# A change to a kernel

A Trainium2 kernel in Tile. Each change is traced through the code before it is run; then its result is given, and at the end why.

## The inputs

From the reference program:

~~~python
D_MODEL = 1024
BATCH = 1
SEQ = 512
DEPTH = 2
N_MIXERS = 2
EXPAND = 2
D_INNER = EXPAND * D_MODEL
M_HEADS = 4
M_HEAD_DIM = D_INNER // M_HEADS
CONV_WIDTH = 4
G_HEADS = 4
G_KEY_DIM = D_INNER // 2
G_KEY_HEAD = G_KEY_DIM // G_HEADS
G_VAL_HEAD = D_INNER // G_HEADS
G_GATE_RANK = 16
G_GATE_TAU = 16.0
G_IN_WIDTH = 2 * G_KEY_DIM + 2 * D_INNER + G_GATE_RANK
CHUNK = 64
NORM_EPS = 1e-6
N_MLSTM_LAYERS = (DEPTH + 1) // 2
N_GLA_LAYERS = DEPTH // 2
kernel_name = 'hybrid_mlstm_gla_sandwich'
_drawn_inputs = setup_inputs
def setup_inputs(seed: int = 0) -> dict:
    key = jax.random.key(seed)
    ks = jax.random.split(key, 24)
    nA, nB, E, D = N_MLSTM_LAYERS, N_GLA_LAYERS, D_INNER, D_MODEL
    def nrm(k, shape, scale=1.0):
        return jax.random.normal(k, shape, jnp.float32) * scale
    f_bias = jnp.linspace(3.0, 6.0, M_HEADS, dtype=jnp.float32)[None, :] + nrm(ks[10], (nA, M_HEADS), 0.1)
    i_bias = nrm(ks[11], (nA, M_HEADS), 0.1)
    return {
        'x': nrm(ks[0], (BATCH, SEQ, D)),
        'pre_norm_w': 1.0 + nrm(ks[1], (DEPTH, D), 0.02),
        'post_norm_w': 1.0 + nrm(ks[2], (DEPTH, D), 0.02),
        'm_w_in': nrm(ks[3], (nA, D, 2 * E), D ** -0.5),
        'm_conv_w': nrm(ks[4], (nA, CONV_WIDTH, E), CONV_WIDTH ** -0.5),
        'm_conv_b': nrm(ks[5], (nA, E), 0.02),
        'm_wq': nrm(ks[6], (nA, M_HEADS, M_HEAD_DIM, M_HEAD_DIM), M_HEAD_DIM ** -0.5),
        'm_wk': nrm(ks[7], (nA, M_HEADS, M_HEAD_DIM, M_HEAD_DIM), M_HEAD_DIM ** -0.5),
        'm_wv': nrm(ks[8], (nA, M_HEADS, M_HEAD_DIM, M_HEAD_DIM), M_HEAD_DIM ** -0.5),
        'm_w_gate': nrm(ks[9], (nA, 3 * E, 2 * M_HEADS), 0.1 * (3 * E) ** -0.5),
        'm_b_gate': jnp.concatenate([i_bias, f_bias], axis=-1),
        'm_norm_w': 1.0 + nrm(ks[12], (nA, E), 0.02),
        'm_skip': 1.0 + nrm(ks[13], (nA, E), 0.02),
        'm_w_out': nrm(ks[14], (nA, E, D), E ** -0.5),
        'g_w_in': nrm(ks[15], (nB, D, G_IN_WIDTH), D ** -0.5),
        'g_w_gate_up': nrm(ks[16], (nB, G_GATE_RANK, G_KEY_DIM), G_GATE_RANK ** -0.5),
        'g_b_gate': nrm(ks[17], (nB, G_KEY_DIM), 0.1),
        'g_norm_w': 1.0 + nrm(ks[18], (nB, E), 0.02),
        'g_w_out': nrm(ks[19], (nB, E, D), E ** -0.5),
    }
def setup_inputs(seed=0):
    import zlib
    import numpy as np
    out = dict(_drawn_inputs(seed))
    spreads = {}
    factors = {}
    for name, (base, spread) in spreads.items():
        noise = np.random.default_rng([zlib.crc32(name.encode()), seed]).standard_normal(out[name].shape)
        drawn = base * np.exp(spread * noise) if base else spread * noise
        out[name] = __import__('jax').numpy.asarray(drawn.astype(out[name].dtype))
    for name, factor in factors.items():
        out[name] = (out[name] * factor).astype(out[name].dtype)
    return out
~~~

## The kernel

This version passes the check below. Parts that the changes do not touch are left out, as marked.

~~~python
from contextlib import ExitStack
import numpy as np
import concourse.bass as bass
import concourse.tile as tile
from concourse import mybir
from concourse._compat import with_exitstack
F32 = mybir.dt.float32
F32R = mybir.dt.float32r
I32 = mybir.dt.int32
AF = mybir.ActivationFunctionType
ALU = mybir.AluOpType
AX = mybir.AxisListType
P = 128
T = 512
D = 1024
E = 2048
KD = D // P
KE = E // P
NH = 4
HT = 4
EPS = 1e-6
NEG = -1.0e30
OFF = [0, 512, 896, 1152]
WID = [512, 384, 256, 128]
SW = 1280
PV_PRE = 0
PV_POST = 16
PV_CW = 32
PV_CB = 96
PV_MNW = 112
PV_SKIP = 128
PV_GB = 144
PV_GNW = 152
PV_BI = 168
PV_BF = 169
NPV = 170
MAX_HALF = 32.0
NT2 = 63
LA = 2
def exact_scores(nc, A, G, qraw, kraw, sq, masks, tmps, pss, mm, lvl_masks):
    for i in range(2):
        nc.sync.dma_start(masks[i], lvl_masks[i])
# ... lines 43 to 45 left out
        for lv, half in enumerate([256, 128, 64, 32, 16, 8, 4, 2, 1, 0]):
# ... lines 47 to 80 left out
def tile_mlstm_gla(ctx, tc, xT, pvec, cst, wg, wvT, w_min, w_qk, w_v, w_mout,
                   w_gqk, w_gr, w_gu, w_gv, w_gz, w_gout, lvl_masks, outT):
    nc = tc.nc
    cp = ctx.enter_context(tc.tile_pool(name="cp", bufs=1))
    wp = ctx.enter_context(tc.tile_pool(name="wp", bufs=3))
    tp = ctx.enter_context(tc.tile_pool(name="tp", bufs=1))
    dp = ctx.enter_context(tc.tile_pool(name="dp", bufs=1, space=bass.MemoryType.DRAM))
    pp = ctx.enter_context(tc.tile_pool(name="pp", bufs=1, space=bass.MemoryType.PSUM))
    ctx.enter_context(tc.manual_schedule(engines={mybir.EngineType.PE, mybir.EngineType.Activation,
                                                  mybir.EngineType.DVE}))
    def t2(name, dt=F32):
        return tp.tile([P, T], dt, tag="t2", bufs=NT2, name=name)
    def t2s(name, n, dt=F32):
        return [t2(f"{name}{i}", dt) for i in range(n)]
    def t5(name, dt=F32):
        return tp.tile([P, SW], dt, tag="t5", bufs=7, name=name)
    def psum(name):
        return pp.tile([P, T], F32, tag="ps", bufs=8, name=name)
    def mm(out, lhsT, rhs, start, stop):
        nc.tensor.matmul(out, lhsT=lhsT, rhs=rhs, start=start, stop=stop)
    HALF = [slice(0, T // 2), slice(T // 2, T)]
    FULL = slice(0, T)
    table = [None]
    def use(name):
        if table[0] != name:
            nc.scalar.preload_act_table_set(name)
            table[0] = name
    LNEXP, SILU = "natural_log_exp_and_others", "silu_and_others"
    def split(hi, lo, src):
        nc.scalar.copy(hi, src)
        nc.vector.tensor_sub(lo, src, hi.bitcast(F32))
    jobs, laters, steps = [], [], []
    def job(fn, *srcs, n=1):
        jobs.append((fn, srcs, n))
    def later(k, fn):
        laters.append([k, fn])
    def load_raw(src):
        raw = wp.tile([P, 1024], F32, tag="raw", name="raw")
        nc.sync.dma_start(raw, src)
        return raw
    def split_chunk(raw, kind):
        if kind == "ring":
            hi = wp.tile([P, 1024], F32R, tag="whi", name="whi")
            lo = wp.tile([P, 1024], F32R, tag="wlo", name="wlo")
        else:
            hi, lo = t5("khi", F32R)[:, 0:1024], t5("klo", F32R)[:, 0:1024]
        split(hi, lo, raw)
        return hi, lo
    def run_jobs():
        srcs = [x for _, ss, _ in jobs for x in ss]
        raws, ready, used = [], [], 0
        for fn, ss, n in jobs:
            used += len(ss)
            while len(ready) < min(used + LA, len(srcs)):
                while len(raws) < min(len(ready) + 3, len(srcs)):
                    raws.append(load_raw(srcs[len(raws)][0]))
                i = len(ready)
                ready.append(split_chunk(raws[i], srcs[i][1]))
            due = [x for x in laters if x[0] <= 1]
            for x in laters:
                x[0] -= 1
            for x in due:
                laters.remove(x)
                x[1]()
            for _ in range(n):
                if steps:
                    steps.pop(0)()
            fn(*ready[used - len(ss):used])
        assert not steps and not laters
        jobs.clear()
    ring = lambda ap: (ap, "ring")
    keep = lambda ap: (ap, "keep")
    use(SILU)
    xt = t2s("x", KD)
    pv = cp.tile([P, NPV], F32, name="pv")
    nc.sync.dma_start(xt[0], xT[0:P])
    nc.sync.dma_start(pv, pvec)
    def col(i, rows=P):
        return pv[0:rows, i:i + 1]
    raw0 = []
    for k in range(1, KD):
        nc.sync.dma_start(xt[k], xT[k * P:(k + 1) * P])
        if k in (1, 5):
            raw0.append(load_raw(w_min[len(raw0)]))
    cs = cp.tile([P, 4 * P + 20], F32, name="cs")
    nc.scalar.dma_start(cs, cst)
# ... lines 167 to 169 left out
    csr = cp.tile([P, 3 * P + 20], F32R, name="csr")
# ... lines 171 to 174 left out
    epst = cp.tile([P, 1], F32, name="epst")
    nc.vector.memset(epst, EPS)
    def rstd_of(acc, n, sl=FULL):
        ps = psum("ssq")[:, sl]
        mm(ps, ones_f, acc[:, sl], True, True)
        rs = t2("rs")
        use(LNEXP)
        nc.scalar.activation(rs[:, sl], ps, AF.Ln, bias=epst, scale=1.0 / n)
        nc.scalar.activation(rs[:, sl], rs[:, sl], AF.Exp, scale=-0.5)
        return rs
    def add_square(acc, src, sl=FULL):
        sq = t2("sq")
        nc.scalar.square(sq[:, sl], src)
        if acc is None:
            return sq
        nc.vector.tensor_add(acc[:, sl], acc[:, sl], sq[:, sl])
        return acc
    def proj(ps, chunk, rhi, rlo, start=True, stop=True, sl=FULL):
        whi, wlo = chunk
        n = len(rhi)
        for k in range(n):
            w = slice(k * P, (k + 1) * P)
            mm(ps, whi[:, w], rhi[k][:, sl], start and k == 0, False)
            mm(ps, whi[:, w], rlo[k][:, sl], False, False)
            mm(ps, wlo[:, w], rhi[k][:, sl], False, stop and k == n - 1)
    def natural(pss, chunk, base, lhi, llo, total):
        whi, wlo = chunk
        for kk in range(2):
            k = base + kk
            w = slice(kk * T, (kk + 1) * T)
            for st in range(4):
                tb = slice(st * P, (st + 1) * P)
                mm(pss[st], lhi[k][:, tb], whi[:, w], k == 0, False)
                mm(pss[st], lhi[k][:, tb], wlo[:, w], False, False)
                mm(pss[st], llo[k][:, tb], whi[:, w], False, k == total - 1)
    ghi, glo = t2s("ghi", KD, F32R), t2s("glo", KD, F32R)
    first = []
    fps = [psum(f"u0{i}") for i in range(2)]
    def first_mm(i, k):
        (whi, wlo), ps = first[i], fps[i]
        w = slice(k * P, (k + 1) * P)
        mm(ps, whi[:, w], ghi[k], k == 0, False)
        mm(ps, whi[:, w], glo[k], False, False)
        mm(ps, wlo[:, w], ghi[k], False, k == KD - 1)
    accx = None
    for k in range(KD):
        nc.scalar.activation(ghi[k], xt[k], AF.Identity, scale=col(PV_PRE + k))
        nc.vector.scalar_tensor_tensor(glo[k], xt[k], col(PV_PRE + k), ghi[k].bitcast(F32),
                                       op0=ALU.mult, op1=ALU.subtract)
        if k in (1, 5):
            first.append(split_chunk(raw0[len(first)], "ring"))
        if k >= 1:
            for kk in ([0, 1] if k == 1 else [k]):
                first_mm(0, kk)
        if k >= 5:
            for kk in (range(6) if k == 5 else [k]):
                first_mm(1, kk)
    for k in range(KD):
        accx = add_square(accx, xt[k])
    nc.vector.tensor_copy(csr[:, 0:3 * P], cs[:, 0:3 * P])
    nc.vector.tensor_copy(csr[:, 3 * P:], cs[:, 4 * P:])
# ... lines 236 to 238 left out
    nc.scalar.dma_start(wgs, wg)
    hhi, hlo = t2s("hhi", KD, F32R), t2s("hlo", KD, F32R)
    uc_d = dp.tile([KE, P, T], F32, name="uc_d")
    gacc = psum("gacc")
    gcount = [0]
    def gate_add(w, hi, lo):
        for r in (hi, lo):
            mm(gacc[0:16, :], w, r, gcount[0] == 0, gcount[0] == 95)
            gcount[0] += 1
    A = [None] * NH
    V = [None] * NH
    st = {}
    uh, ul, ch, cl, q, kq = ({} for _ in range(6))
    def u_evac(n, src):
        uh[n], ul[n] = t2("uhi", F32R), t2("ulo", F32R)
        split(uh[n], ul[n], src)
        c = t2("conv")
        nc.scalar.activation(c, src, AF.Identity, bias=col(PV_CB + n), scale=col(PV_CW + 48 + n))
# ... lines 257 to 259 left out
        def act():
            uc = t2("uc")
            use(SILU)
            nc.scalar.activation(uc, c, AF.Silu)
            nc.sync.dma_start(uc_d[n], uc)
            ch[n], cl[n] = t2("chi", F32R), t2("clo", F32R)
            split(ch[n], cl[n], uc)
        later(1, act)
    def u_scaled(n, ps):
        u = t2("u32")
        nc.vector.tensor_mul(u, ps, st["rsx"])
        u_evac(n, u)
    def h_step(k):
        hf = t2("hf")
        nc.vector.scalar_tensor_tensor(hf, xt[k], col(PV_PRE + k), st["rsx"], op0=ALU.mult, op1=ALU.mult)
        split(hhi[k], hlo[k], hf)
    def u_job(n):
        def run(chunk):
            ps = psum("u")
            if n < 4:
                proj(ps, chunk, ghi, glo)
                if n == 2:
                    st["rsx"] = rstd_of(accx, D)
                    for i in range(2):
                        u_scaled(i, fps[i])
                u_scaled(n, ps)
                if n == 3:
                    steps.extend([lambda k=k: h_step(k) for k in range(KD)])
            else:
                proj(ps, chunk, hhi, hlo)
                u_evac(n, ps)
        job(run, ring(w_min[n]))
    def load_fold(h):
        st["wvt", h] = t2s("wvt", 4)
        for et in range(4):
            nc.sync.dma_start(st["wvt", h][et], wvT[h, et])
    def fold(h):
        ps = psum("gf")[:, 0:32].rearrange("p (a b) -> p a b", b=8)
        wt = st["wvt", h]
        for kt in range(4):
            for et in range(4):
                mm(ps[:, kt, :], wt[et][:, kt * P:(kt + 1) * P], wgs[:, 32 + 4 * h + et, :], et == 0, et == 3)
        o = wur[:, 4 * h:4 * h + 4, :]
        nc.scalar.copy(o[:, :, 0:8], ps)
        nc.vector.tensor_sub(o[:, :, 8:16], ps, o[:, :, 0:8].bitcast(F32))
        if h == 0:
            nc.scalar.copy(wgr[:, :, 0:8], wgs[:, 0:32, :])
            nc.vector.tensor_sub(wgr[:, :, 8:16], wgs[:, 0:32, :], wgr[:, :, 0:8].bitcast(F32))
    def v_evac(h, pss):
        V[h] = t2s(f"V{h}", 4)
        for i in range(4):
            vs = tp.tile([P, 1], F32, tag="vs", bufs=4, name="vs")
            vr = t2("vr")
            nc.scalar.activation(vr, pss[i], AF.Copy, accum_out=vs)
            vm = tp.tile([P, 1], F32, tag="vm", bufs=4, name="vm")
            nc.vector.tensor_scalar_mul(vm, vs, -1.0 / T)
            nc.vector.tensor_scalar_add(V[h][i], vr, vm)
    def v_job(h, c):
        def run(chunk):
            if c == 0:
                st["v"] = [psum("v") for _ in range(4)]
            pss = st["v"]
            natural(pss, chunk, 2 * c, [uh[4 * h + i] for i in range(4)], [ul[4 * h + i] for i in range(4)], 4)
            if c == 1:
                for i in range(4):
                    gate_add(wur[:, 4 * h + i, :], uh[4 * h + i], ul[4 * h + i])
                later(2 if h else 1, lambda: v_evac(h, pss))
        job(run, ring(w_v[2 * h + c]))
    def qk_job(h, which, c):
        d = (q, kq)[which]
        def run(chunk):
            whi, wlo = chunk
            for e in range(2):
                n = 4 * h + 2 * c + e
                ps = psum("qk")
                for k in range(4):
                    w = slice(k * 256 + e * P, k * 256 + (e + 1) * P)
                    mm(ps, whi[:, w], ch[4 * h + k], k == 0, False)
                    mm(ps, whi[:, w], cl[4 * h + k], False, False)
                    mm(ps, wlo[:, w], ch[4 * h + k], False, k == 3)
                d[n] = t2("qkh", F32R), t2("qkl", F32R)
                split(*d[n], ps)
            def gates():
                for e in range(2):
                    n = 4 * h + 2 * c + e
                    gate_add(wgr[:, 16 * which + n, :], *d[n])
            later(2, gates)
        job(run, ring(w_qk[which, 2 * h + c]))
    def score(h):
        A[h] = t5(f"A{h}")
        for sb in range(4):
            ps = psum("sc")
            ts = slice(sb * P, T)
            sl = slice(sb * P, (sb + 1) * P)
            o = ps[:, 0:WID[sb]]
            for i in range(4):
                n = 4 * h + i
                mm(o, kq[n][0][:, sl], q[n][0][:, ts], i == 0, False)
                mm(o, kq[n][0][:, sl], q[n][1][:, ts], False, False)
                mm(o, kq[n][1][:, sl], q[n][0][:, ts], False, i == 3)
            nc.scalar.mul(A[h][:, OFF[sb]:OFF[sb] + WID[sb]], o, float(T) ** -0.5)
    zs = [None] * KE
    znext = [0]
    def z_job(n=1):
        i = znext[0]
        znext[0] += 1
        def run(chunk):
            ps = psum("z")
            proj(ps, chunk, hhi, hlo)
            def act():
                zs[i] = t2(f"z{i}")
                use(SILU)
                nc.scalar.activation(zs[i], ps, AF.Silu)
            later(1, act)
        job(run, ring(w_min[16 + i]), n=n)
    for h in range(NH):
        for i in range(4):
            if 4 * h + i >= 2:
                u_job(4 * h + i)
            if i == 2:
                job(lambda h=h: load_fold(h), n=0)
        job(lambda h=h: fold(h))
        for c in range(2):
            v_job(h, c)
        if h:
            job(lambda h=h: score(h - 1))
        for which in range(2):
# ... lines 387 to 389 left out
    br = tp.tile([P, T], F32R, tag="br", name="br")
    ac = cp.tile([P, 4 * R16], F32, name="ac")
    g = {}
    def rows(name):
        g[name] = t2(name)[0:R16, :]
        return g[name]
    def gates1():
        nc.vector.memset(br.bitcast(F32), 0.0)
        nc.vector.memset(rows("zr"), 0.0)
        nc.scalar.copy(rows("gs"), gacc[0:16, :])
    def gates2():
        ips, fps = psum("ips"), psum("fps")
# ... lines 402 to 420 left out
    def gates3():
        nc.scalar.copy(br[0:16, :], g["bb"])
        nc.scalar.copy(br[64:80, :], g["mrow"])
        nc.vector.tensor_sub(br[32:48, :], g["bb"], br[0:16, :].bitcast(F32))
        nc.vector.tensor_sub(br[96:112, :], g["mrow"], br[64:80, :].bitcast(F32))
        aps = psum("aps")
        for sb in range(4):
            nc.tensor.transpose(aps[:, sb * R16:(sb + 1) * R16], g["ar"][:, sb * P:(sb + 1) * P],
                                ident[0:R16, 0:R16])
        nc.vector.tensor_copy(ac, aps[:, 0:4 * R16])
    yhi, ylo = [None] * KE, [None] * KE
    S, VS, EM = {}, {}, {}
    def split_scores(h):
        S[h] = t5("shi", F32R), t5("slo", F32R)
        split(*S[h], A[h])
# ... lines 436 to 452 left out
    def split_v(h):
        VS[h] = t2s("vhi", 4, F32R), t2s("vlo", 4, F32R)
        for i in range(4):
            split(VS[h][0][i], VS[h][1][i], V[h][i])
    def attend(ps, h, vt):
        vs = slice(vt * P, (vt + 1) * P)
        (shi, slo), (vhi, vlo) = S[h], VS[h]
        for sb in range(4):
            o = ps[:, sb * P:T]
            sl = slice(OFF[sb], OFF[sb] + WID[sb])
            mm(o, vhi[sb][:, vs], shi[:, sl], sb == 0, False)
            mm(o, vhi[sb][:, vs], slo[:, sl], False, False)
            mm(o, vlo[sb][:, vs], shi[:, sl], False, sb == 3)
    HC, ACC = {}, {}
    def m_num(h):
        den = psum("den")
        shi, slo = S[h]
        for sb in range(4):
            sl = slice(OFF[sb], OFF[sb] + WID[sb])
            mm(den[:, sb * P:T], ones_r, shi[:, sl], sb == 0, False)
            mm(den[:, sb * P:T], ones_r, slo[:, sl], False, sb == 3)
        ad = t2("ad")
        nc.scalar.activation(ad, den, AF.Abs)
        nc.vector.tensor_max(ad, ad, EM[h])
        rd = t2("rd")
        nc.vector.reciprocal(rd, ad)
        HC[h] = t2s("hc", 4)
        acc = None
        for vt in range(4):
            ps = psum("num")
            attend(ps, h, vt)
            nc.vector.tensor_mul(HC[h][vt], ps, rd)
            acc = add_square(acc, HC[h][vt])
        ACC[h] = acc
    def m_rstd(h):
        st["rs", h] = rstd_of(ACC[h], T)
    def m_y(h, vt):
        n = 4 * h + vt
        uc = t2("ucr")
        nc.sync.dma_start(uc, uc_d[n])
        y = HC[h][vt]
        nc.vector.scalar_tensor_tensor(y, y, col(PV_MNW + n), st["rs", h], op0=ALU.mult, op1=ALU.mult)
        nc.vector.scalar_tensor_tensor(y, uc, col(PV_SKIP + n), y, op0=ALU.mult, op1=ALU.add)
        nc.vector.tensor_mul(y, y, zs[n])
        yhi[n], ylo[n] = t2(f"yhi{n}", F32R), t2(f"ylo{n}", F32R)
        split(yhi[n], ylo[n], y)
    z_job()
    job(lambda: (score(NH - 1), gates1()))
    job(gates2)
    z_job()
    z_job()
# ... lines 504 to 508 left out
    z_job()
    for h in range(NH - 1):
        job(lambda h=h: m_num(h))
        z_job()
        job(lambda h=h: m_rstd(h), n=0)
        job(lambda h=h: (m_y(h, 0), split_v(h + 1)), n=0)
        z_job()
        job(lambda h=h: [m_y(h, vt) for vt in range(1, 4)], n=0)
        if h + 2 < NH:
            job(lambda h=h: decay(h + 2), n=0)
        z_job()
        if h == 2:
            z_job()
    job(lambda: m_num(NH - 1))
    OUT = {}
    def out_job(src, layer, n, c, parts, after=None, w=1):
        def run(chunk):
            r = slice(8 * c, 8 * c + 8)
            if c == 0:
                OUT["ps", n] = psum("op")
            for sl in parts:
                ps = OUT["ps", n][:, sl]
                proj(ps, chunk, yhi[r], ylo[r], c == 0, c == 1, sl)
                if c == 1:
                    if n == 0:
                        OUT["o"] = t2s("o", KD)
                        OUT["acc"] = None
                    nc.scalar.copy(OUT["o"][n][:, sl], ps)
                    OUT["acc"] = add_square(OUT["acc"], ps, sl)
            if after:
                after()
        job(run, ring(src[2 * n + c]), n=w)
    def residual(layer, half, src, done):
        sl = HALF[half]
        def rstd():
            OUT["rs", half] = rstd_of(OUT["acc"], D, sl)
        def add(k):
            o = OUT["o"][k][:, sl]
            x = t2("xr")[:, sl]
            nc.sync.dma_start(x, src(k)[:, sl])
            nc.vector.scalar_tensor_tensor(o, o, col(PV_POST + 8 * layer + k), OUT["rs", half][:, sl],
                                           op0=ALU.mult, op1=ALU.mult)
            nc.vector.tensor_add(o, o, x)
            done(k, o, sl)
        return rstd, add
    NFULL = 2
    def out_stage(src, layer, early, after_half, after_all):
        for n in range(6):
            out_job(src, layer, n, 0, [FULL if n < NFULL else HALF[0]], early.get(n))
        for n in range(6):
            out_job(src, layer, n, 1, [FULL if n < NFULL else HALF[0]])
        for n in range(6, KD):
            for c in range(2):
                out_job(src, layer, n, c, [HALF[0]])
        for n in range(NFULL, KD):
            for c in range(2):
                out_job(src, layer, n, c, [HALF[1]], after_half if (n, c) == (NFULL, 0) else None)
        after_all()
    x1_d = dp.tile([KD, P, T], F32, name="x1_d")
    ghi2, glo2 = [None] * KD, [None] * KD
    def early0():
        m_rstd(NH - 1)
        steps.extend([lambda vt=vt: m_y(NH - 1, vt) for vt in range(4)])
    x_rows = lambda k: xT[k * P:(k + 1) * P]
    acc2 = {}
    def x1_done(k, x1, sl):
        if ghi2[k] is None:
            ghi2[k], glo2[k] = t2(f"g2h{k}", F32R), t2(f"g2l{k}", F32R)
        nc.scalar.activation(ghi2[k][:, sl], x1, AF.Identity, scale=col(PV_PRE + 8 + k))
        nc.vector.scalar_tensor_tensor(glo2[k][:, sl], x1, col(PV_PRE + 8 + k),
                                       ghi2[k][:, sl].bitcast(F32), op0=ALU.mult, op1=ALU.subtract)
        acc2[sl.start] = add_square(acc2.get(sl.start), x1, sl)
        nc.sync.dma_start(x1_d[k][:, sl], x1)
    def after_half0():
        rstd, add = residual(0, 0, x_rows, x1_done)
        steps.append(rstd)
        steps.extend([lambda k=k: add(k) for k in range(KD)])
    rstdB, addB = residual(0, 1, x_rows, x1_done)
    def after_all0():
        pass
    out_stage(w_mout, 0, {2: early0}, after_half0, after_all0)
    wrst, guw = [None] * 2, [None] * 2
    def gla_weights():
        wgrr = t2("wgrr")[:, 0:128].rearrange("p (a b) -> p a b", b=16)
        nc.sync.dma_start(wgrr, w_gr)
        for i in range(2):
            wrst[i] = t2(f"wrst{i}", F32R)[:, 0:384].rearrange("p (k a b c) -> p k a b c", k=4, a=3, b=2)
            gur = t2("gur")
            for g6 in range(6):
                nc.sync.dma_start(gur[16 * g6:16 * (g6 + 1), :], w_gu[:, i * T:(i + 1) * T])
            for g3 in range(3):
                ws, wd = wgrr[:, 4 * i:4 * i + 4, :], wrst[i]
                nc.scalar.copy(wd[:, :, g3, 0, :], ws)
                nc.vector.tensor_sub(wd[:, :, g3, 1, :], ws, wd[:, :, g3, 0, :].bitcast(F32))
            guw[i] = t2(f"guw{i}", F32R)
            nc.scalar.copy(guw[i][0:96], gur[0:96])
            nc.vector.tensor_sub(guw[i][64:96], gur[64:96], guw[i][64:96].bitcast(F32))
    rst = tp.tile([96, T], F32R, tag="br", name="rst")
    rs1 = cp.tile([P, T], F32, name="rs1")
    rcol = cp.tile([P, 4], F32, name="rcol")
    def low_rank(half):
        sl = HALF[half]
        ps = psum("rps")[0:96, sl]
        for k in range(KD):
            lw = wrst[k // 4][:, k % 4].rearrange("p a b c -> p (a b c)")
            mm(ps, lw, ghi2[k][:, sl], k == 0, False)
            mm(ps, lw, glo2[k][:, sl], False, k == KD - 1)
        st["rps", half] = ps
    def low_rank_evac(half):
        sl = HALF[half]
        r = t2("r")[0:96, sl]
        nc.vector.tensor_mul(r, st["rps", half], rs1[0:96, sl])
        nc.scalar.copy(rst[:, sl], r)
        nc.vector.tensor_sub(rst[32:64, sl], r[32:64], rst[32:64, sl].bitcast(F32))
    def pre_rstd(half):
        sl = HALF[half]
        ps = psum("ssq")[:, sl]
        mm(ps, ones_f, acc2[sl.start][:, sl], True, True)
        use(LNEXP)
        nc.scalar.activation(rs1[:, sl], ps, AF.Ln, bias=epst, scale=1.0 / D)
        nc.scalar.activation(rs1[:, sl], rs1[:, sl], AF.Exp, scale=-0.5)
    def rstd_columns():
        ps = psum("rc")
        for i in range(4):
            nc.tensor.transpose(ps[:, i * P:(i + 1) * P], rs1[:, i * P:(i + 1) * P], ident)
        nc.vector.tensor_copy(rcol, ps.rearrange("p (a b) -> p a b", b=P)[:, :, 0])
    G = [None] * 8
    nref = cp.tile([P, 8], F32, name="nref")
    psc, nsc, pbi, nbi = (cp.tile([P, 8], F32, name=f"gx{i}") for i in range(4))
    def gate_up(j):
        ps = psum("gu")
        mm(ps, guw[j // 4][0:96, j % 4 * P:(j % 4 + 1) * P], rst, True, True)
        ax, mn = t2("ax"), t2("mn")
        nc.scalar.activation(ax, ps, AF.Abs, bias=col(PV_GB + j))
        nc.vector.tensor_scalar(mn, ps, scalar1=col(PV_GB + j), scalar2=0.0, op0=ALU.add, op1=ALU.min)
        use(LNEXP)
        nc.scalar.activation(ax, ax, AF.Exp, scale=-1.0)
        nc.scalar.activation(ax, ax, AF.Ln, bias=1.0)
        G[j] = t2(f"G{j}")
        gg = G[j]
        nc.vector.tensor_tensor_scan(gg, mn, ax, 0.0, op0=ALU.add, op1=ALU.subtract)
        c = slice(j, j + 1)
        nc.vector.tensor_scalar_mul(nref[:, c], gg[:, T - 1:T], -1.0 / 32.0)
        nc.vector.tensor_scalar(psc[:, c], nref[:, c], scalar1=MAX_HALF, scalar2=1.0 / 16.0,
                                op0=ALU.is_le, op1=ALU.mult)
        nc.vector.tensor_scalar_mul(nsc[:, c], psc[:, c], -1.0)
        nc.vector.tensor_scalar(pbi[:, c], psc[:, c], scalar1=nref[:, c], scalar2=16.0,
                                op0=ALU.mult, op1=ALU.mult)
        nc.vector.tensor_scalar_mul(nbi[:, c], pbi[:, c], -1.0)
    qraw, kraw = [None] * 8, [None] * 8
    sqk = [None] * 2
    def gqk(which, j, chunk, sl=FULL):
        raw = (qraw, kraw)[which]
        if raw[j] is None:
            raw[j] = t2("qkraw")
        ps = psum("gqk")[:, sl]
        proj(ps, chunk, ghi2, glo2, True, True, sl)
        return lambda: nc.vector.tensor_mul(raw[j][:, sl], ps, rs1[:, sl])
    def gscale(which, j):
        e = t2("e")
        use(LNEXP)
        if which == 0:
            nc.scalar.activation(e, G[j], AF.Exp, scale=psc[:, j:j + 1], bias=pbi[:, j:j + 1])
        else:
            nc.scalar.activation(e, G[j], AF.Exp, scale=nsc[:, j:j + 1], bias=nbi[:, j:j + 1])
        if j < 4 and sqk[j // 2] is None:
            sqk[j // 2] = t2s(f"sqk{j // 2}", 4)
        nc.vector.tensor_mul(sqk[j // 2 % 2][2 * which + j % 2], (qraw, kraw)[which][j], e)
    def gscore(h):
        sq = sqk[h % 2]
        A[h] = t5(f"GA{h}")
        for sb in range(4):
            ps = psum("gsc")
            o = ps[:, 0:WID[sb]]
            for i in range(2):
                mm(o, sq[2 + i][:, sb * P:(sb + 1) * P], sq[i][:, sb * P:T], i == 0, i == 1)
            nc.scalar.mul(A[h][:, OFF[sb]:OFF[sb] + WID[sb]], o, 1.0 / 16)
            d = A[h][:, OFF[sb]:OFF[sb] + P]
            nc.gpsimd.affine_select(d, d, pattern=[[1, P]], compare_op=ALU.is_ge, fill=0.0, base=0,
                                    channel_multiplier=-1)
    kept = {}
    def kept_a(w, j):
        def run(chunk):
            kept[w, j] = chunk
            later(1, gqk(w, j, chunk, HALF[0]))
        job(run, keep(w_gqk[w, j]), n=2)
    def kept_b(w, j):
        job(lambda: later(1, gqk(w, j, kept[w, j], HALF[1])))
    head = [(0, 0), (1, 0), (0, 1)]
    job(lambda: (pre_rstd(0), gla_weights()), n=0)
    kept_a(*head[0])
    job(lambda: (rstdB(), steps.extend([lambda k=k: addB(k) for k in range(KD)])), n=0)
    kept_a(*head[1])
    kept_a(*head[2])
    job(lambda: low_rank(0), n=2)
    job(lambda: low_rank_evac(0), n=8)
    job(lambda: pre_rstd(1))
    job(lambda: low_rank(1))
    job(lambda: low_rank_evac(1))
    kept_b(*head[0])
    kept_b(*head[1])
    job(lambda: gate_up(0))
    kept_b(*head[2])
    job(lambda: gate_up(1))
    job(rstd_columns)
    gq = [1, 2, 3, 4, 5, 6, 7]
    def full_qk(w, j, after):
        def run(chunk):
            ev = gqk(w, j, chunk)
            later(1, lambda: (ev(), after and after()))
        job(run, ring(w_gqk[w, j]))
    full_qk(1, 1, lambda: (gscale(0, 0), gscale(1, 0), gate_up(2)))
    for h in range(1, NH):
        for i, (w, j) in enumerate([(0, 0), (1, 0), (0, 1), (1, 1)]):
            def after(h=h, i=i):
                if i == 0:
                    gscale(0, 2 * h - 1)
                    gscale(1, 2 * h - 1)
                if i == 1 and 2 * h + 1 < 8:
                    gate_up(2 * h + 1)
                if i == 2:
                    gscore(h - 1)
                    gscale(0, 2 * h)
                    gscale(1, 2 * h)
                if i == 3 and 2 * h + 2 < 8:
                    gate_up(2 * h + 2)
            full_qk(w, 2 * h + j, after)
    def gv_job(h, c):
        def run(chunk):
            if c == 0:
                st["gv", h] = [psum("gv") for _ in range(4)]
            pss = st["gv", h]
            natural(pss, chunk, 2 * c, ghi2, glo2, 8)
            if c == 3:
                def evac():
                    VS[h] = t2s("gvhi", 4, F32R), t2s("gvlo", 4, F32R)
                    for i in range(4):
                        hi, lo = VS[h][0][i], VS[h][1][i]
                        nc.scalar.activation(hi, pss[i], AF.Identity, scale=rcol[:, i:i + 1])
                        nc.vector.scalar_tensor_tensor(lo, pss[i], rcol[:, i:i + 1], hi.bitcast(F32),
                                                       op0=ALU.mult, op1=ALU.subtract)
                later(1, evac)
        job(run, ring(w_gv[h, c]))
    mx = cp.tile([P, 1], F32, name="mx")
    mx1 = cp.tile([1, 1], F32, name="mx1")
    wide = cp.tile([1, 1], I32, name="wide")
    def range_test():
        nc.vector.reduce_max(mx, nref, axis=AX.X)
        mxp = psum("mxp")
        nc.tensor.transpose(mxp[0:1, 0:P], mx, ident)
        nc.vector.reduce_max(mx1, mxp[0:1, 0:P], axis=AX.X)
        nc.vector.tensor_scalar(wide, mx1, scalar1=MAX_HALF, scalar2=None, op0=ALU.is_gt)
    def branch():
        pss = [psum("lv") for _ in range(2)]
        for ps in pss:
            nc.vector.memset(ps[:, 0:1], 0.0)
        flag = nc.values_load(wide[0:1, 0:1], min_val=0, max_val=1)
        with tc.If(flag):
            exact_scores(nc, A, G, qraw, kraw, sqk[0], [t.bitcast(I32) for t in sqk[1][0:2]], sqk[1][2:4],
                         pss, mm, lvl_masks)
        table[0] = None
    def g_att(h):
        pt = t2s("pt", 4)
        acc = None
        for vt in range(4):
            n = 4 * h + vt
            ps = psum("o")
            attend(ps, h, vt)
            nc.vector.scalar_tensor_tensor(pt[vt], ps, col(PV_GNW + n), zs[n], op0=ALU.mult, op1=ALU.mult)
            acc = add_square(acc, ps)
        HC[h], ACC[h] = pt, acc
    def g_y(h, vt):
        n = 4 * h + vt
        y = HC[h][vt]
        nc.vector.tensor_mul(y, y, st["rs", h])
        yhi[n], ylo[n] = t2(f"gyhi{n}", F32R), t2(f"gylo{n}", F32R)
        split(yhi[n], ylo[n], y)
    def gz_job(n):
        def run(chunk):
            ps = psum("gz")
            proj(ps, chunk, ghi2, glo2)
            zs[n] = t2(f"gz{n}")
            nc.vector.tensor_mul(zs[n], ps, rs1)
            def act():
                use(SILU)
                nc.scalar.activation(zs[n], zs[n], AF.Silu)
            later(1, act)
        job(run, ring(w_gz[n]))
    gz_job(0)
    job(lambda: (gscale(0, 7), gscale(1, 7), range_test()))
    gz_job(1)
    job(lambda: gscore(NH - 1))
    gz_job(2)
    job(branch)
    gz_job(3)
    for c in range(4):
        gv_job(0, c)
    job(lambda: split_scores(0))
    for h in range(NH):
        if h + 1 < NH:
            for c in range(4):
                gv_job(h + 1, c)
        job(lambda h=h: g_att(h))
        if h + 1 < NH:
            gz_job(4 * h + 4)
            job(lambda h=h: (m_rstd(h), split_scores(h + 1)), n=0)
            for i in range(1, 4):
                gz_job(4 * h + 4 + i)
                job(lambda h=h, i=i: (g_y(h, i - 1), g_y(h, 3) if i == 3 else None))
    def early1():
        m_rstd(NH - 1)
        steps.extend([lambda vt=vt: g_y(NH - 1, vt) for vt in range(4)])
    def x_done(k, x, sl):
        nc.sync.dma_start(outT[k * P:(k + 1) * P, sl], x)
    x1_rows = lambda k: x1_d[k]
    def after_half1():
        rstd, add = residual(1, 0, x1_rows, x_done)
        steps.append(rstd)
        steps.extend([lambda k=k: add(k) for k in range(KD)])
    def after_all1():
        rstd, add = residual(1, 1, x1_rows, x_done)
        job(lambda: (rstd(), [add(k) for k in range(KD)]), n=9)
    out_stage(w_gout, 1, {2: early1}, after_half1, after_all1)
    run_jobs()
def _host(inputs):
    a = {k: np.ascontiguousarray(np.asarray(v)) for k, v in inputs.items()}
    cc = np.ascontiguousarray
    out = {}
    out["xT"] = cc(a["x"].reshape(T, D).T)
    pm = lambda v: v.reshape(-1, P).T
    c1 = lambda v: np.concatenate([np.repeat(v, 4), np.zeros(P - 16, np.float32)])[:, None]
    bg = a["m_b_gate"].reshape(8)
    out["pvec"] = cc(np.concatenate([
        pm(a["pre_norm_w"]), pm(a["post_norm_w"]), pm(a["m_conv_w"]), pm(a["m_conv_b"]),
        pm(a["m_norm_w"]), pm(a["m_skip"]), pm(a["g_b_gate"]), pm(a["g_norm_w"]),
        c1(bg[:4]), c1(bg[4:])], axis=1))
    cst = np.zeros((P, 4 * P + 20), np.float32)
    cst[:, 0:P] = np.eye(P)
    cst[:, P:2 * P] = 1.0
    s, t = np.meshgrid(np.arange(P), np.arange(P), indexing="ij")
    cst[:, 2 * P:3 * P] = np.where(t < s, NEG, 0.0)
    for h in range(4):
        for sb in range(4):
            j = 4 * h + sb
            for base in (0, 8):
                cst[base + h, 3 * P + j] = 1.0
                cst[base + 4 + h, 3 * P + 16 + j] = 1.0
            cst[j, 3 * P + 32:3 * P + 36] = (np.arange(4) >= sb)
            cst[j, 4 * P + j] = 1.0
            cst[32 + j, 4 * P + j] = 1.0
        cst[64 + 4 * h, 4 * P + 16 + h] = 1.0
        cst[96 + 4 * h, 4 * P + 16 + h] = 1.0
    out["cst"] = cst
    out["wg"] = cc(a["m_w_gate"].reshape(48, P, 8).transpose(1, 0, 2))
    wv = a["m_wv"].reshape(4, 512, 512)
    out["wvT"] = cc(wv.transpose(0, 2, 1).reshape(4, 4, P, 512))
    colc = lambda w, kt, n: cc(w.reshape(kt, P, w.shape[1] // n, n).transpose(2, 1, 0, 3).reshape(-1, P, kt * n))
    rowc = lambda w: cc(w.reshape(w.shape[0] // 256, 2, P, w.shape[1]).transpose(0, 2, 1, 3).reshape(-1, P, 1024))
    out["w_min"] = colc(a["m_w_in"].reshape(D, 2 * E), 8, P)
    out["w_qk"] = np.stack([np.concatenate([colc(a[n].reshape(4, 512, 512)[h], 4, 256) for h in range(4)])
                            for n in ("m_wq", "m_wk")])
    out["w_v"] = np.concatenate([rowc(wv[h]) for h in range(4)])
    outc = lambda w: cc(w.reshape(2, 8, P, 8, P).transpose(3, 0, 2, 1, 4).reshape(16, P, 1024))
    out["w_mout"] = outc(a["m_w_out"].reshape(E, D))
    gw = a["g_w_in"].reshape(D, 6160)
    out["w_gqk"] = np.stack([colc(gw[:, 0:1024], 8, P), colc(gw[:, 1024:2048], 8, P)])
    out["w_gr"] = cc(gw[:, 6144:].reshape(8, P, 16).transpose(1, 0, 2))
    out["w_gu"] = cc(a["g_w_gate_up"].reshape(16, 1024))
    out["w_gv"] = np.stack([rowc(cc(gw[:, 2048 + 512 * h:2048 + 512 * (h + 1)])) for h in range(4)])
    out["w_gz"] = colc(gw[:, 4096:6144], 8, P)
    out["w_gout"] = outc(a["g_w_out"].reshape(E, D))
    lm = np.zeros((8, P, P), np.int32)
    for i, half in enumerate([64, 32, 16, 8, 4, 2, 1]):
        lm[i] = (s // (2 * half) == t // (2 * half)) & (s % (2 * half) < half) & (t % (2 * half) >= half)
    lm[7] = s == t
    out["lvl_masks"] = lm.reshape(2, 4, P, P).transpose(0, 2, 1, 3).reshape(2, P, 4 * P)
    return {k: cc(v) for k, v in out.items()}
_INS = ["xT", "pvec", "cst", "wg", "wvT", "w_min", "w_qk", "w_v", "w_mout",
        "w_gqk", "w_gr", "w_gu", "w_gv", "w_gz", "w_gout", "lvl_masks"]
def kernel(**inputs):
# ... lines 889 to 893 left out
    for name in _INS:
        arr = host[name]
        arrays[f"in_{name}"] = arr
        args.append(nc.dram_tensor(f"in_{name}", arr.shape, mybir.dt.from_np(arr.dtype), kind="ExternalInput").ap())
    args.append(nc.dram_tensor("out_dram", (D, T), F32, kind="ExternalOutput").ap())
# ... lines 899 to 903 left out
~~~

## The check

Each version is built for the chip and then run in the instruction-level simulator with its race detector on. The run must end, and the outputs must be finite and agree with the reference within bounds. A version can fail by a data race, a semaphore race, a deadlock, NaN or inf, wrong values, a read of memory that it has not written, or a refusal by the build. The simulator fills memory that was never written with NaN and refuses most reads of bytes that still belong to an earlier tile. Tile gives a tile its slot at its first write; tiles of one tag take their slots in the order in which the code first writes them, while other ready work may be reordered; a deadlock over slots is found when the kernel is built. The race detector takes semaphore waits and drains, with what follows from them, as order. Queue order serves between TensorE's matmuls and transposes, except in the row-tile case below; on another engine it does not order a compute instruction's write after an earlier compute instruction's read, whatever the distance. It also counts as data races, when nothing orders them, two engines on one PSUM bank and 32-partition quadrant, reads included; two matmuls from different row tiles of one tiling mode into one bank and quadrant; and two Pool instructions in which different Q7 cores both read or both write the same 16 partitions, the cores being counted from each operand's start partition. A wait on an engine's compute instruction covers its earlier compute instructions. Most reads of SBUF or PSUM bytes last written under another tensor's name are refused, padding included.

## Change 1, to the kernel above

~~~diff
--- before.py
+++ after.py
@@ -122,10 +122,17 @@
         if kind == "ring":
             hi = wp.tile([P, 1024], F32R, tag="whi", name="whi")
             lo = wp.tile([P, 1024], F32R, tag="wlo", name="wlo")
+        elif kind == "keep":
+            hi, lo = t5("khi", F32R)[:, 0:1024], t5("klo", F32R)[:, 0:1024]
         else:
-            hi, lo = t5("khi", F32R)[:, 0:1024], t5("klo", F32R)[:, 0:1024]
+            hi, lo = t2s("khi", 2, F32R), t2s("klo", 2, F32R)
+            for i in range(2):
+                split(hi[i], lo[i], raw[:, i * T:(i + 1) * T])
+            return hi, lo
         split(hi, lo, raw)
-        return hi, lo
+        return [hi[:, 0:T], hi[:, T:]], [lo[:, 0:T], lo[:, T:]]
+    def part(w, off, n):
+        return w[off // T][:, off % T:off % T + n]
     def run_jobs():
         srcs = [x for _, ss, _ in jobs for x in ss]
         raws, ready, used = [], [], 0
@@ -193,29 +200,29 @@
         whi, wlo = chunk
         n = len(rhi)
         for k in range(n):
-            w = slice(k * P, (k + 1) * P)
-            mm(ps, whi[:, w], rhi[k][:, sl], start and k == 0, False)
-            mm(ps, whi[:, w], rlo[k][:, sl], False, False)
-            mm(ps, wlo[:, w], rhi[k][:, sl], False, stop and k == n - 1)
+            wh, wl = part(whi, k * P, P), part(wlo, k * P, P)
+            mm(ps, wh, rhi[k][:, sl], start and k == 0, False)
+            mm(ps, wh, rlo[k][:, sl], False, False)
+            mm(ps, wl, rhi[k][:, sl], False, stop and k == n - 1)
     def natural(pss, chunk, base, lhi, llo, total):
         whi, wlo = chunk
         for kk in range(2):
             k = base + kk
-            w = slice(kk * T, (kk + 1) * T)
+            wh, wl = whi[kk], wlo[kk]
             for st in range(4):
                 tb = slice(st * P, (st + 1) * P)
-                mm(pss[st], lhi[k][:, tb], whi[:, w], k == 0, False)
-                mm(pss[st], lhi[k][:, tb], wlo[:, w], False, False)
-                mm(pss[st], llo[k][:, tb], whi[:, w], False, k == total - 1)
+                mm(pss[st], lhi[k][:, tb], wh, k == 0, False)
+                mm(pss[st], lhi[k][:, tb], wl, False, False)
+                mm(pss[st], llo[k][:, tb], wh, False, k == total - 1)
     ghi, glo = t2s("ghi", KD, F32R), t2s("glo", KD, F32R)
     first = []
     fps = [psum(f"u0{i}") for i in range(2)]
     def first_mm(i, k):
         (whi, wlo), ps = first[i], fps[i]
-        w = slice(k * P, (k + 1) * P)
-        mm(ps, whi[:, w], ghi[k], k == 0, False)
-        mm(ps, whi[:, w], glo[k], False, False)
-        mm(ps, wlo[:, w], ghi[k], False, k == KD - 1)
+        wh, wl = part(whi, k * P, P), part(wlo, k * P, P)
+        mm(ps, wh, ghi[k], k == 0, False)
+        mm(ps, wh, glo[k], False, False)
+        mm(ps, wl, ghi[k], False, k == KD - 1)
     accx = None
     for k in range(KD):
         nc.scalar.activation(ghi[k], xt[k], AF.Identity, scale=col(PV_PRE + k))
@@ -333,10 +340,10 @@
                 n = 4 * h + 2 * c + e
                 ps = psum("qk")
                 for k in range(4):
-                    w = slice(k * 256 + e * P, k * 256 + (e + 1) * P)
-                    mm(ps, whi[:, w], ch[4 * h + k], k == 0, False)
-                    mm(ps, whi[:, w], cl[4 * h + k], False, False)
-                    mm(ps, wlo[:, w], ch[4 * h + k], False, k == 3)
+                    wh, wl = part(whi, k * 256 + e * P, P), part(wlo, k * 256 + e * P, P)
+                    mm(ps, wh, ch[4 * h + k], k == 0, False)
+                    mm(ps, wh, cl[4 * h + k], False, False)
+                    mm(ps, wl, ch[4 * h + k], False, k == 3)
                 d[n] = t2("qkh", F32R), t2("qkl", F32R)
                 split(*d[n], ps)
             def gates():
@@ -372,12 +379,13 @@
                 nc.scalar.activation(zs[i], ps, AF.Silu)
             later(1, act)
         job(run, ring(w_min[16 + i]), n=n)
+    load_fold(0)
     for h in range(NH):
+        if h:
+            job(lambda h=h: load_fold(h), n=0)
         for i in range(4):
             if 4 * h + i >= 2:
                 u_job(4 * h + i)
-            if i == 2:
-                job(lambda h=h: load_fold(h), n=0)
         job(lambda h=h: fold(h))
         for c in range(2):
             v_job(h, c)
@@ -477,23 +485,37 @@
         rd = t2("rd")
         nc.vector.reciprocal(rd, ad)
         HC[h] = t2s("hc", 4)
-        acc = None
+        sqs = []
         for vt in range(4):
             ps = psum("num")
             attend(ps, h, vt)
             nc.vector.tensor_mul(HC[h][vt], ps, rd)
-            acc = add_square(acc, HC[h][vt])
-        ACC[h] = acc
+            sqs.append(t2("sq"))
+            nc.scalar.square(sqs[vt], HC[h][vt])
+        for vt in range(1, 4):
+            nc.vector.tensor_add(sqs[0], sqs[0], sqs[vt])
+        ACC[h] = sqs[0]
+        for vt in range(2):
+            load_uc(4 * h + vt)
+    def load_uc(n):
+        st["uc", n] = t2("ucr")
+        nc.sync.dma_start(st["uc", n], uc_d[n])
     def m_rstd(h):
         st["rs", h] = rstd_of(ACC[h], T)
     def m_y(h, vt):
         n = 4 * h + vt
-        uc = t2("ucr")
-        nc.sync.dma_start(uc, uc_d[n])
+        if vt + 2 < 4:
+            load_uc(n + 2)
+        uc = st["uc", n]
         y = HC[h][vt]
         nc.vector.scalar_tensor_tensor(y, y, col(PV_MNW + n), st["rs", h], op0=ALU.mult, op1=ALU.mult)
         nc.vector.scalar_tensor_tensor(y, uc, col(PV_SKIP + n), y, op0=ALU.mult, op1=ALU.add)
         nc.vector.tensor_mul(y, y, zs[n])
+        if vt:
+            y_split(n - 1, HC[h][vt - 1])
+        if vt == 3:
+            y_split(n, y)
+    def y_split(n, y):
         yhi[n], ylo[n] = t2(f"yhi{n}", F32R), t2(f"ylo{n}", F32R)
         split(yhi[n], ylo[n], y)
     z_job()
@@ -521,27 +543,26 @@
             z_job()
     job(lambda: m_num(NH - 1))
     OUT = {}
-    def out_job(src, layer, n, c, parts, after=None, w=1):
+    def out_job(src, n, c, half, after=None, w=1):
+        sl = HALF[half]
         def run(chunk):
             r = slice(8 * c, 8 * c + 8)
             if c == 0:
                 OUT["ps", n] = psum("op")
-            for sl in parts:
-                ps = OUT["ps", n][:, sl]
-                proj(ps, chunk, yhi[r], ylo[r], c == 0, c == 1, sl)
-                if c == 1:
-                    if n == 0:
-                        OUT["o"] = t2s("o", KD)
-                        OUT["acc"] = None
-                    nc.scalar.copy(OUT["o"][n][:, sl], ps)
-                    OUT["acc"] = add_square(OUT["acc"], ps, sl)
+            ps = OUT["ps", n][:, sl]
+            proj(ps, chunk, yhi[r], ylo[r], c == 0, c == 1, sl)
+            if c == 1:
+                if n == 0 and half == 0:
+                    OUT["o"] = t2s("o", KD)
+                nc.scalar.copy(OUT["o"][n][:, sl], ps)
+                OUT["acc", half] = add_square(OUT["acc", half] if n else None, ps, sl)
             if after:
                 after()
         job(run, ring(src[2 * n + c]), n=w)
     def residual(layer, half, src, done):
         sl = HALF[half]
         def rstd():
-            OUT["rs", half] = rstd_of(OUT["acc"], D, sl)
+            OUT["rs", half] = rstd_of(OUT["acc", half], D, sl)
         def add(k):
             o = OUT["o"][k][:, sl]
             x = t2("xr")[:, sl]
@@ -551,18 +572,17 @@
             nc.vector.tensor_add(o, o, x)
             done(k, o, sl)
         return rstd, add
-    NFULL = 2
-    def out_stage(src, layer, early, after_half, after_all):
+    def out_stage(src, early, after_half, after_all):
         for n in range(6):
-            out_job(src, layer, n, 0, [FULL if n < NFULL else HALF[0]], early.get(n))
+            out_job(src, n, 0, 0, early.get(n))
         for n in range(6):
-            out_job(src, layer, n, 1, [FULL if n < NFULL else HALF[0]])
+            out_job(src, n, 1, 0)
         for n in range(6, KD):
             for c in range(2):
-                out_job(src, layer, n, c, [HALF[0]])
-        for n in range(NFULL, KD):
+                out_job(src, n, c, 0)
+        for n in range(KD):
             for c in range(2):
-                out_job(src, layer, n, c, [HALF[1]], after_half if (n, c) == (NFULL, 0) else None)
+                out_job(src, n, c, 1, after_half if (n, c) == (0, 0) else None)
         after_all()
     x1_d = dp.tile([KD, P, T], F32, name="x1_d")
     ghi2, glo2 = [None] * KD, [None] * KD
@@ -586,7 +606,7 @@
     rstdB, addB = residual(0, 1, x_rows, x1_done)
     def after_all0():
         pass
-    out_stage(w_mout, 0, {2: early0}, after_half0, after_all0)
+    out_stage(w_mout, {2: early0}, after_half0, after_all0)
     wrst, guw = [None] * 2, [None] * 2
     def gla_weights():
         wgrr = t2("wgrr")[:, 0:128].rearrange("p (a b) -> p a b", b=16)
@@ -687,52 +707,53 @@
             nc.gpsimd.affine_select(d, d, pattern=[[1, P]], compare_op=ALU.is_ge, fill=0.0, base=0,
                                     channel_multiplier=-1)
     kept = {}
-    def kept_a(w, j):
+    def kept_a(w, j, kind):
         def run(chunk):
             kept[w, j] = chunk
             later(1, gqk(w, j, chunk, HALF[0]))
-        job(run, keep(w_gqk[w, j]), n=2)
+        job(run, (w_gqk[w, j], kind), n=2)
     def kept_b(w, j):
-        job(lambda: later(1, gqk(w, j, kept[w, j], HALF[1])))
-    head = [(0, 0), (1, 0), (0, 1)]
+        job(lambda: later(2, gqk(w, j, kept[w, j], HALF[1])))
+    head = [(0, 0), (1, 0), (0, 1), (1, 1), (0, 2)]
     job(lambda: (pre_rstd(0), gla_weights()), n=0)
-    kept_a(*head[0])
+    kept_a(*head[0], "keep")
     job(lambda: (rstdB(), steps.extend([lambda k=k: addB(k) for k in range(KD)])), n=0)
-    kept_a(*head[1])
-    kept_a(*head[2])
+    kept_a(*head[1], "keep")
+    kept_a(*head[2], "keep")
     job(lambda: low_rank(0), n=2)
+    kept_a(*head[3], "keep2")
+    kept_a(*head[4], "keep2")
     job(lambda: low_rank_evac(0), n=8)
+    job(lambda: low_rank(1))
+    kept_b(*head[0])
     job(lambda: pre_rstd(1))
-    job(lambda: low_rank(1))
     job(lambda: low_rank_evac(1))
-    kept_b(*head[0])
     kept_b(*head[1])
+    kept_b(*head[2])
     job(lambda: gate_up(0))
-    kept_b(*head[2])
+    kept_b(*head[3])
     job(lambda: gate_up(1))
+    kept_b(*head[4])
     job(rstd_columns)
-    gq = [1, 2, 3, 4, 5, 6, 7]
     def full_qk(w, j, after):
         def run(chunk):
             ev = gqk(w, j, chunk)
             later(1, lambda: (ev(), after and after()))
         job(run, ring(w_gqk[w, j]))
-    full_qk(1, 1, lambda: (gscale(0, 0), gscale(1, 0), gate_up(2)))
-    for h in range(1, NH):
-        for i, (w, j) in enumerate([(0, 0), (1, 0), (0, 1), (1, 1)]):
-            def after(h=h, i=i):
-                if i == 0:
-                    gscale(0, 2 * h - 1)
-                    gscale(1, 2 * h - 1)
-                if i == 1 and 2 * h + 1 < 8:
-                    gate_up(2 * h + 1)
-                if i == 2:
-                    gscore(h - 1)
-                    gscale(0, 2 * h)
-                    gscale(1, 2 * h)
-                if i == 3 and 2 * h + 2 < 8:
-                    gate_up(2 * h + 2)
-            full_qk(w, 2 * h + j, after)
+    rest = [(w, j) for h in range(NH) for w, j in ((0, 2 * h), (1, 2 * h), (0, 2 * h + 1), (1, 2 * h + 1))
+            if (w, j) not in head]
+    todo = [lambda: gate_up(2), lambda: (gscale(0, 0), gscale(1, 0)), lambda: gate_up(3),
+            lambda: (gscale(0, 1), gscale(1, 1))]
+    for j in range(2, 8):
+        if j + 2 < 8:
+            todo.append(lambda j=j: gate_up(j + 2))
+        if j % 2 == 0:
+            todo.append(lambda j=j: gscore(j // 2 - 1))
+        if j < 7:
+            todo.append(lambda j=j: (gscale(0, j), gscale(1, j)))
+    for i, (w, j) in enumerate(rest):
+        a, b = len(todo) * i // len(rest), len(todo) * (i + 1) // len(rest)
+        full_qk(w, j, lambda fs=todo[a:b]: [f() for f in fs])
     def gv_job(h, c):
         def run(chunk):
             if c == 0:
@@ -753,7 +774,6 @@
     mx1 = cp.tile([1, 1], F32, name="mx1")
     wide = cp.tile([1, 1], I32, name="wide")
     def range_test():
-        nc.vector.reduce_max(mx, nref, axis=AX.X)
         mxp = psum("mxp")
         nc.tensor.transpose(mxp[0:1, 0:P], mx, ident)
         nc.vector.reduce_max(mx1, mxp[0:1, 0:P], axis=AX.X)
@@ -781,8 +801,7 @@
         n = 4 * h + vt
         y = HC[h][vt]
         nc.vector.tensor_mul(y, y, st["rs", h])
-        yhi[n], ylo[n] = t2(f"gyhi{n}", F32R), t2(f"gylo{n}", F32R)
-        split(yhi[n], ylo[n], y)
+        y_split(n, y)
     def gz_job(n):
         def run(chunk):
             ps = psum("gz")
@@ -794,8 +813,9 @@
                 nc.scalar.activation(zs[n], zs[n], AF.Silu)
             later(1, act)
         job(run, ring(w_gz[n]))
+    job(lambda: nc.vector.reduce_max(mx, nref, axis=AX.X), n=0)
     gz_job(0)
-    job(lambda: (gscale(0, 7), gscale(1, 7), range_test()))
+    job(lambda: (range_test(), gscale(0, 7), gscale(1, 7)))
     gz_job(1)
     job(lambda: gscore(NH - 1))
     gz_job(2)
@@ -828,7 +848,7 @@
     def after_all1():
         rstd, add = residual(1, 1, x1_rows, x_done)
         job(lambda: (rstd(), [add(k) for k in range(KD)]), n=9)
-    out_stage(w_gout, 1, {2: early1}, after_half1, after_all1)
+    out_stage(w_gout, {2: early1}, after_half1, after_all1)
     run_jobs()
 def _host(inputs):
     a = {k: np.ascontiguousarray(np.asarray(v)) for k, v in inputs.items()}
~~~

### Trace

1. Hunks in order.
- `split_chunk` returns two 512-wide halves each of hi and lo. A new kind "keep2" puts 4 `t2` tiles behind one chunk instead of 2 `t5` tiles, and `part` indexes the halves.
- `proj`, `natural`, `first_mm` and `qk_job` use the new form.
- `load_fold(0)` moves to before the jobs, and `load_fold(h)` to before the u jobs of its head.
- `m_num` keeps 4 `sq` tiles and prefetches 2 `ucr`. `m_y` prefetches two ahead and splits one step late.
- `out_job` handles one half per job, with one accumulator per half. `out_stage` runs 8x2 jobs for half 1.
- Five kept chunks; `low_rank(1)` and one `kept_b` now precede `pre_rstd(1)`, and the `kept_b` evacuation is `later(2)`.
- A `todo` list replaces `after(h, i)`. `reduce_max(mx, nref)` moves earlier.

2. Is `part` right everywhere? `proj` k=0: half 0, 0:128. k=3: half 0, 384:512. k=4: half 1, 0:128. k=7: half 1, 384:512. `qk_job` k=1,e=1: offset 384, half 0. k=2,e=0: 512, half 1 at 0. k=3,e=1: 896, half 1 at 384. No 128-wide piece straddles a half. `natural` takes `whi[kk]`, the former `kk*T` slice. Every `chunk` consumer (u, v, qk, z, out, gqk, gv, gz) goes through these. "keep2" splits `raw[:, i*T:(i+1)*T]` for i=0,1 and so writes both tiles completely. Closed.

3. Does the earlier `load_fold` exhaust the 63 `t2` slots? At the top: x 8, ghi/glo 16, accx 1, wvt 4, far below. The worst head is h=3. Up to `conv` of n=15: hhi/hlo 16, wgs/wgr/wur 3, V0-2 12, q/kq of head 2 16, wvt 4, uh/ul 8, ch/cl of 12-14 6, conv 1 = 66. That is three over the 63. Next come uc, chi and clo of n=15, in the `fold` job before `fold`'s own lines. Is that a cycle? The fold matmuls are TensorE work. They need wvt, wgs and a PSUM bank, not uh/ul, conv, chi or clo of n=15, so they finish and free wvt's 4 slots and wgs's one while ScalarE waits. The total at this point does not depend on where in the head wvt was loaded. When `load_fold(3)` itself is reached, about 55 are live, plus 4. Closed.

4. The extra n=0 job shifts `laters`. `gates` of the last qk job now runs at the first u job of the next head, one job sooner; `d[n]` was split before it was queued. The total of `gate_add` calls is 48*2=96, so `gcount == 95` still closes the group. For h steps: u_job(3) queues 8, fold takes 1, v 2, qk 4 (the loop over c is among the left-out lines), and u_job(4) pops the eighth before its `proj`. The n=0 job pops none. Closed on the printed lines.

5. `m_num` slots. At m_num(2), fourth `sq`: hhi/hlo 16, V3 4, VS2 8, zs 12-8=4, y 16, hc 4, sq 4, rd 1, one remaining EM 1 = 58. After the adds three sq and rd go and two ucr come: 56. m_num(1) gives about 55 and m_num(0) about 52. `ad` is freed by the reciprocal. At m_num(3) the hhi/hlo tiles are no longer needed. No overflow shows.

6. `ucr` data: m_num loads vt 0,1; m_y(0) loads 2, m_y(1) loads 3; m_y(2) and m_y(3) load none. Each is read from `st["uc", n]` after its DMA. `uc_d[n]` was stored under the same name in `act`. The late split: vt=1 splits 0, vt=2 splits 1, vt=3 splits 2 and 3. For head 3 the steps are popped at out jobs n=3,4,5 and at (0, c=1) before its fn, so yhi[12..15] exist when `r = 8..16` is first read. Closed.

7. `out_job` halves. Each c==0 makes a new bank tile, and its first matmul starts the group. Half 0 holds 6 `op` tiles open, and `m_rstd`'s ssq comes when 3 are open: within 8. `OUT["acc", half]` is None at n=0, so each half and layer starts fresh. `after_half` runs in (0,0) of half 1, after half 0's n=7,c=1. Its 9 steps drain within 15 jobs. `OUT["o"]` is made only at n==0, half 0, so half 1 does not discard it. Half 0's o columns are written before `add(k)`. Slots at add(7): y 32, o 8, ghi2/glo2 16, rs 1, acc1 1, acc2 1, xr 1, sq 1 = 61. That fits.

8. Kept chunks. With LA=2, the keep2 splits of head[3] and head[4] are traced at head[1] and head[2]. The y tiles are freed by out matmuls already earlier in order. Live then: o 8, ghi2/glo2 16, keep2 8, qkraw 5, weights about 7, a few temporaries: under 50. `t5`: three kept pairs make 6, GA0 the seventh.

9. Is `low_rank(1)` reading ghi2 half 1 before addB writes it? The 8 addB steps pop 2 each at head[1], head[2], low_rank(0), head[3]: done before `low_rank(1)`. Is rs1 half 1 read before `pre_rstd(1)`? kept_b(head[0]) queues k=2. At the `pre_rstd(1)` job it is not due and falls to 1, and the fn writes rs1. At `low_rank_evac(1)` it is due and reads written data. Without the 2 this would be an unwritten read; `later(2, ...)` closes it. The later kept_b calls follow `pre_rstd(1)`.

10. `todo` has 4+3+2+3+2+2=16 entries over 11 jobs, bounds 0,1,2,4,5,7,8,10,11,13,14,16. Jobs: i0 (1,2): gate 2; i1 (0,3): scale 0; i2 (1,3): gate 3, scale 1; i3: gate 4; i4 (1,4): gscore 0, scale 2; i5: gate 5; i6 (1,5): scale 3, gate 6; i7: gscore 1; i8 (1,6): scale 4, gate 7; i9: scale 5; i10: gscore 2, scale 6. kraw[2] is evacuated at i0, qraw[2] (kept_b(head[4]), k=2) before i0's fn. Scale 4 overwrites sqk[0] after gscore 0, and scale 6 overwrites sqk[1] after gscore 1. G[j] always precedes scale j. gate 7 writes the last `nref` column before `reduce_max`. Slots before the branch: ghi2/glo2 16, raws 16, G 8, sqk 8, plus a few. Closed.

11. Engines and rules. Keep2 tiles are F32R in SBUF, written by a ScalarE copy and a VectorE subtract, and read by TensorE, which reads SBUF as the Trainium skill's SBUF page allows. `reduce_max` on `mx` and the transpose are on two engines, and Tile supplies the wait. Activation tables: `use` is traced in run order, and Square is among the fillers of every set.

12. Weighing: no fault found. The riskiest new access is the read of `rs1[:, HALF[1]]` by the early kept_b, closed by `later(2, ...)`. The residual risk is `t2` pressure, with 66 counted for 63 slots at head 3 and unseen decay temporaries beside the larger `m_num`. The forecast is a pass.

Verdict before the run: it passes the check (chance of passing: 85 in 100).

### Result

The version passed the check.

## Why change 1 passed

A near version read memory that it had not written, or went out of bounds:

~~~text
RuntimeError: Attempt to read data for sbuf tensor o0_4294 (id: 744) accessed memory that's potentially conflicting with
  - sq_3606 (line 92, id: 656)
~~~

From that version to this one (the hunks that bear on the fault; 3 others are left out):

~~~diff
--- before.py
+++ after.py
@@ -544,18 +544,17 @@
     job(lambda: m_num(NH - 1))
     OUT = {}
-    def out_job(src, layer, n, c, parts, after=None, w=1):
+    def out_job(src, n, c, half, after=None, w=1):
+        sl = HALF[half]
         def run(chunk):
             r = slice(8 * c, 8 * c + 8)
             if c == 0:
                 OUT["ps", n] = psum("op")
-            for sl in parts:
-                ps = OUT["ps", n][:, sl]
-                proj(ps, chunk, yhi[r], ylo[r], c == 0, c == 1, sl)
-                if c == 1:
-                    if n == 0:
-                        OUT["o"] = t2s("o", KD)
-                        OUT["acc"] = None
-                    nc.scalar.copy(OUT["o"][n][:, sl], ps)
-                    OUT["acc"] = add_square(OUT["acc"], ps, sl)
+            ps = OUT["ps", n][:, sl]
+            proj(ps, chunk, yhi[r], ylo[r], c == 0, c == 1, sl)
+            if c == 1:
+                if n == 0 and half == 0:
+                    OUT["o"] = t2s("o", KD)
+                nc.scalar.copy(OUT["o"][n][:, sl], ps)
+                OUT["acc", half] = add_square(OUT["acc", half] if n else None, ps, sl)
             if after:
                 after()
@@ -574,16 +573,15 @@
             done(k, o, sl)
         return rstd, add
-    NFULL = 0
-    def out_stage(src, layer, early, after_half, after_all):
+    def out_stage(src, early, after_half, after_all):
         for n in range(6):
-            out_job(src, layer, n, 0, [FULL if n < NFULL else HALF[0]], early.get(n))
+            out_job(src, n, 0, 0, early.get(n))
         for n in range(6):
-            out_job(src, layer, n, 1, [FULL if n < NFULL else HALF[0]])
+            out_job(src, n, 1, 0)
         for n in range(6, KD):
             for c in range(2):
-                out_job(src, layer, n, c, [HALF[0]])
-        for n in range(NFULL, KD):
+                out_job(src, n, c, 0)
+        for n in range(KD):
             for c in range(2):
-                out_job(src, layer, n, c, [HALF[1]], after_half if (n, c) == (NFULL, 0) else None)
+                out_job(src, n, c, 1, after_half if (n, c) == (0, 0) else None)
         after_all()
     x1_d = dp.tile([KD, P, T], F32, name="x1_d")
~~~

The place most likely to break is `out_job`, once half 1 also runs n=0.

The near version has `NFULL = 0`, so half 1 starts at n=0. Its guard is only `if n == 0:`, and that job runs `OUT["o"] = t2s("o", KD)` a second time. `after_half0` has queued its steps in the preceding job (0, 0). The (0, 1) job pops `rstd` before its own function, then replaces `OUT["o"]`. `add(0)`, popped at (1, 0), reads `OUT["o"][0][:, HALF[0]]`. The new tile has been written only in half 1, and the other columns still hold an earlier tile's bytes. The message fits: `o0_4294` is read over `sq_3606`. It names the tile but not the reading instruction, so `add(0)` in layer 0 is the likely reader.

This version guards with `if n == 0 and half == 0`, so half 1 fills the other columns of the same tiles. `OUT["acc", half]` gives each half its own accumulator.

The kernel before the change was protected by `NFULL = 2`: n=0 ran once over `FULL`, and half 1 began at n=2.

The deciding rule, from the stated check and the message, is that most reads of bytes still belonging to an earlier tile are refused.

On a chip. No chip run of this version is shown, and a pass in the simulator leaves that open.

The trace in hindsight. Step 7 decided it: "made only at n==0, half 0, so half 1 does not discard it". That is the guard the near version lacks, though step 12 ranked the `rs1` read as riskier.

One false number, in step 4: "The total of `gate_add` calls is 48*2=96". There are 48 calls and 96 matmuls; the close at `gcount == 95` still holds.

Step 11's "Square is among the fillers of every set" is a guess: the ScalarE page names relu, copy, identity and abs.

Steps 3 to 5 rested partly on left-out lines (`u_evac`, the qk loop, `decay`). The pass settles the slot doubt for the build, including the uc tile that follows the 66 counted at head 3.

To carry over. When a loop is changed so that its first index runs once per half, check every allocation or reset guarded by that index alone, and whether queued steps still read the object it replaces.
